# A change to a kernel

A Trainium2 kernel in raw Bass. Each change is traced through the code before it is run; then its result is given, and at the end why.

## The inputs

From the reference program:

~~~python
D_MODEL = 1024
BATCH = 1
SEQ = 4096
DEPTH = 1
CHUNK = 64
D_MIX = D_MODEL
D_SSM = D_MIX // 2
SSM_GROUP = 16
SSM_GROUPS = D_SSM // SSM_GROUP
SSM_STATE = 64
D_ATTN = D_MIX - D_SSM
HEAD_DIM = 64
N_Q_HEADS = D_ATTN // HEAD_DIM
N_KV_HEADS = 2
Q_PER_KV = N_Q_HEADS // N_KV_HEADS
WINDOW = 128
WINDOW_CHUNKS = WINDOW // CHUNK
NUM_BUCKETS = 32
MAX_DISTANCE = 128
RMS_EPS = 1e-6
NEG_INF = -1e30
KV_WIDTH = N_KV_HEADS * HEAD_DIM
SPLITS = (D_SSM, 2 * D_SSM, 2 * D_SSM + D_ATTN, 2 * D_SSM + D_ATTN + KV_WIDTH, 2 * D_SSM + D_ATTN + 2 * KV_WIDTH)
D_IN = 2 * D_SSM + D_ATTN + 2 * KV_WIDTH + D_ATTN
kernel_name = "hymba_s5_swa_sink_hybrid"
_drawn_inputs = setup_inputs
def setup_inputs(seed: int = 0) -> dict:
    key = jax.random.key(seed)
    ks = jax.random.split(key, 18)
    f32 = jnp.float32
    nrm = lambda k, shp, sc: jax.random.normal(k, shp, f32) * sc
    x = jax.random.normal(ks[0], (BATCH, SEQ, D_MODEL), f32)
    norm_g = 1.0 + nrm(ks[1], (DEPTH, D_MODEL), 0.02)
    w_in = nrm(ks[2], (DEPTH, D_MODEL, D_IN), D_MODEL ** -0.5)
    ssm_lambda_re = -0.5 + nrm(ks[3], (DEPTH, SSM_GROUPS, SSM_STATE), 0.01)
    ssm_lambda_im = (jnp.pi * jnp.arange(SSM_STATE, dtype=f32))[None, None, :] + nrm(ks[4], (DEPTH, SSM_GROUPS, SSM_STATE), 0.01)
    ssm_log_dt = jax.random.uniform(ks[5], (DEPTH, SSM_GROUPS), f32, math.log(1e-3), math.log(1e-1))
    ssm_b_re = nrm(ks[6], (DEPTH, SSM_GROUPS, SSM_STATE, SSM_GROUP), (2 * SSM_GROUP) ** -0.5)
    ssm_b_im = nrm(ks[7], (DEPTH, SSM_GROUPS, SSM_STATE, SSM_GROUP), (2 * SSM_GROUP) ** -0.5)
    ssm_c_re = nrm(ks[8], (DEPTH, SSM_GROUPS, SSM_GROUP, SSM_STATE), SSM_STATE ** -0.5)
    ssm_c_im = nrm(ks[9], (DEPTH, SSM_GROUPS, SSM_GROUP, SSM_STATE), SSM_STATE ** -0.5)
    ssm_d = nrm(ks[10], (DEPTH, D_SSM), 1.0)
    ssm_glu_w = nrm(ks[11], (DEPTH, D_SSM, D_SSM), D_SSM ** -0.5)
    ssm_glu_b = nrm(ks[12], (DEPTH, D_SSM), 0.01)
    attn_sinks = nrm(ks[13], (DEPTH, N_Q_HEADS), 0.5)
    rel_bias = nrm(ks[14], (NUM_BUCKETS, N_Q_HEADS), 0.1)
    w_out = nrm(ks[15], (DEPTH, D_MIX, D_MODEL), D_MIX ** -0.5)
    final_norm_g = 1.0 + nrm(ks[16], (D_MODEL,), 0.02)
    return {"x": x, "norm_g": norm_g, "w_in": w_in,
            "ssm_lambda_re": ssm_lambda_re, "ssm_lambda_im": ssm_lambda_im, "ssm_log_dt": ssm_log_dt,
            "ssm_b_re": ssm_b_re, "ssm_b_im": ssm_b_im, "ssm_c_re": ssm_c_re, "ssm_c_im": ssm_c_im,
            "ssm_d": ssm_d, "ssm_glu_w": ssm_glu_w, "ssm_glu_b": ssm_glu_b,
            "attn_sinks": attn_sinks, "rel_bias": rel_bias, "w_out": w_out, "final_norm_g": final_norm_g}
def setup_inputs(seed=0):
    import zlib
    import numpy as np
    out = dict(_drawn_inputs(seed))
    spreads = {}
    factors = {'norm_g': 8.0,
     'ssm_lambda_re': 64.0,
     'ssm_lambda_im': 32.072,
     'ssm_log_dt': 33.352,
     'ssm_b_re': 45.496,
     'ssm_b_im': 45.56,
     'ssm_c_re': 45.312,
     'ssm_c_im': 45.736,
     'ssm_glu_b': 64.0,
     'attn_sinks': 8.0,
     'rel_bias': 8.0,
     'final_norm_g': 8.198}
    for name, (base, spread) in spreads.items():
        noise = np.random.default_rng([zlib.crc32(name.encode()), seed]).standard_normal(out[name].shape)
        drawn = base * np.exp(spread * noise) if base else spread * noise
        out[name] = __import__('jax').numpy.asarray(drawn.astype(out[name].dtype))
    for name, factor in factors.items():
        out[name] = (out[name] * factor).astype(out[name].dtype)
    return out
~~~

## The kernel

This version passes the check below. Parts that the changes do not touch are left out, as marked.

~~~python
import math
from contextlib import ExitStack
import numpy as np
import concourse.bass as bass
from concourse import mybir
F32 = mybir.dt.float32
F16 = mybir.dt.float16
I32 = mybir.dt.int32
ALU = mybir.AluOpType
ACT = mybir.ActivationFunctionType
AX = mybir.AxisListType.X
ABSMAX = bass.bass_isa.ReduceOp.absmax
ds = bass.ds
P = 128
SEQ, D = 4096, 1024
KT = D // P
D_SSM, GROUP, STATE = 512, 16, 64
# ... lines 18 to 24 left out
U0, GS0, Q0, K0, V0, GA0 = 0, 512, 1024, 1536, 1664, 1792
# ... lines 26 to 42 left out
class Chain:
    def __init__(self, eng, sem, base=0):
        self.eng, self.sem, self.base, self.n = eng, sem, base, 0
    def link(self, ins):
        self.n += 1
        ins.then_inc(self.sem, 1)
        self.eng.wait_ge(self.sem, self.base + self.n)
class Layer:
# ... lines 51 to 62 left out
    def sb(self, ctx, name, shape, dt=F32):
        return ctx.enter_context(self.nc.sbuf_tensor(f"{self.stage}_{name}", shape, dt))
    def ps(self, ctx, name, shape, dt=F32):
        return ctx.enter_context(self.nc.psum_tensor(f"{self.stage}_{name}", shape, dt))
    def sem(self, ctx, *names):
        got = [ctx.enter_context(self.nc.semaphore(f"{self.stage}_{n}")) for n in names]
        return got if len(got) > 1 else got[0]
    def build(self):
        self.stage = "all"
        with ExitStack() as ctx:
            self.ident = self.sb(ctx, "ident", [P, P])
            self.theta_hi = self.sb(ctx, "theta_hi", [P, GROUPS])
            self.theta_lo = self.sb(ctx, "theta_lo", [P, GROUPS])
            self.rho = self.sb(ctx, "rho", [P, GROUPS])
            self.bias_all = self.sb(ctx, "bias_all", [P, 2, 4, P])
            self.bias_first = self.sb(ctx, "bias_first", [P, 2, 4, P])
            self.sink = self.sb(ctx, "sink", [P, 8])
            self.minus_half = self.sb(ctx, "minus_half", [P, 1])
            with ExitStack() as wctx:
                self.w_parts = self.sb(wctx, "w_parts", [P, KT + 2, D_IN])
# ... lines 83 to 88 stand in the diff
            self.attention()
            self.ssm_scan()
            self.out_projection()
    def preparation(self):
        nc, i, self.stage = self.nc, self.i, "preparation"
        with ExitStack() as ctx:
            sb = lambda n, s: self.sb(ctx, n, s)
            H2 = P // 2
            spare = self.w_parts[:, 0:2, :].rearrange("p a m -> p (a m)")
# ... lines 98 to 114 left out
            w_in = sb("w_in_ssm", [P, 2, 4, 2, P])
            kpad = sb("kpad", [GROUP, GROUPS, (2 * STEP - 1) * GROUP])
            skip = sb("skip", [GROUP, GROUPS])
            skip_eye = sb("skip_eye", [GROUP, GROUPS, GROUP])
            table = sb("table", [BUCKETS, HEADS])
            hot = sb("hot", [BUCKETS, LINE])
            line = sb("line", [HEADS, LINE])
# ... lines 122 to 128 stand in the diff
            k_ps = self.ps(ctx, "k_ps", [P, 2, 4, P])
            line_ps = self.ps(ctx, "line_ps", [P, 512])
            loaded, c_loaded, ident_set, ident_ready, dt_ready, decay_ready, reduced, trig_ready, dve, pool = self.sem(
                ctx, "loaded", "c_loaded", "ident_set", "ident_ready", "dt_ready", "decay_ready", "reduced",
                "trig_ready", "dve", "pool")
            ct_done, c_ready, pw_ready, g_ready, ca_ready, bb_ready, wt_done, w_copied, w_swapped, k_done, k_copied = \
                self.sem(ctx, "ct_done", "c_ready", "pw_ready", "g_ready", "ca_ready", "bb_ready", "wt_done", "w_copied",
                         "w_swapped", "k_done", "k_copied")
            kpad_ready, w2_ready, stored, arg_ready = self.sem(ctx, "kpad_ready", "w2_ready", "stored", "arg_ready")
            w_stored = [self.sem(ctx, f"w_stored{n}") for n in range(2)]
# ... lines 139 to 157 stand in the diff
                def load(dst, src, sem=loaded):
                    sp.dma_start(dst, src).then_inc(sem, 16)
                    n_loads[0] += 1
                with nc.allow_non_contiguous_dma(reason="small transposed parameters"):
                    for half in (slice(0, H2), slice(H2, P)):
                        load(s("lre")[half], i["ssm_lambda_re"][0].rearrange("g p -> p g"))
                        load(s("lim")[half], i["ssm_lambda_im"][0].rearrange("g p -> p g"))
# ... lines 165 to 175 left out
                    sp.dma_start(gain[:, :], i["norm_g"][0].rearrange("(k p) -> p k", p=P)).then_inc(g_loaded, 16)
                sp.dma_start(table[:, :], i["rel_bias"]).then_inc(bias_loaded, 16)
                sp.dma_start(hot[:, :], i["one_hot"]).then_inc(bias_loaded, 16)
                for k in range(KT):
                    sp.dma_start(self.w_parts[:, k + 2, :], w_rows[k]).then_inc(w_loaded[k], 16)
# ... lines 181 to 193 left out
                for kv in range(2):
                    for r in range(2):
                        rows = slice(64 * r, 64 * r + 64)
                        for e, c0, key, n in ((1, 0, 0, P), (0, 0, 64, 64), (0, 64, 0, 64)):
                            src = bass.AP(self.lines.tensor, self.lines.offset + (kv * 4 + r) * CHUNK * LINE + 63 + key,
                                          [[LINE - 1, 64], [2 * CHUNK * LINE, 2], [1, n]])
                            sp.dma_start(self.bias_all[rows, kv, 2 * e:2 * e + 2, c0:c0 + n], src).then_inc(bias_in, 16)
# ... lines 201 to 208 left out
                sp.wait_ge(w2_ready, 1)
# ... lines 210 to 221 left out
            def _(act):
                act.wait_ge(loaded, 16 * n_loads[0])
                nc.scalar.activation(s("dt"), s("ldt"), ACT.Exp).then_inc(dt_ready, 1)
                act.wait_ge(arg_ready, 1)
                nc.scalar.activation(s("mag"), s("decay"), ACT.Exp).then_inc(decay_ready, 1)
                act.wait_ge(reduced, 1)
                nc.scalar.activation(s("sin"), s("ang"), ACT.Sin)
                nc.scalar.activation(s("sin_half"), s("ang"), ACT.Sin, scale=0.5).then_inc(trig_ready, 1)
                for q in range(GROUPS // 4):
                    act.wait_ge(wt_done, q + 1)
# ... lines 232 to 246 stand in the diff
                tt = lambda o, a, b, op: c.link(nc.vector.tensor_tensor(o, a, b, op))
                ts = lambda o, a, x, y, op0, op1: c.link(nc.vector.tensor_scalar(o, a, x, y, op0, op1))
                stt = lambda o, a, x, b, op0, op1: c.link(nc.vector.scalar_tensor_tensor(
                    out=o, in0=a, scalar=x, in1=b, op0=op0, op1=op1))
                M, A, S = ALU.mult, ALU.add, ALU.subtract
                nc.vector.memset(self.minus_half[:, :], -0.5)
                nc.vector.memset(zeros[:, :], 0.0).then_inc(zeroed, 1)
# ... lines 254 to 266 left out
                ts(s("whole"), s("turns"), ROUND, ROUND, A, S)
# ... lines 268 to 273 left out
                ts(s("whole"), s("t8"), ROUND, ROUND, A, S)
                tt(s("t8"), s("t8"), s("whole"), S)
                ts(self.theta_hi[:, :], s("t8"), ROUND / 2 ** 14, ROUND / 2 ** 14, A, S)
                tt(self.theta_lo[:, :], s("t8"), self.theta_hi[:, :], S)
# ... lines 278 to 297 left out
                tt(s("a"), s("a"), s("b"), S)
# ... lines 299 to 301 left out
                for l in range(1, STEP):
                    tt(s("a"), pw[:, l, 0], pw[:, 1, 0], M)
                    tt(s("b"), pw[:, l, 1], pw[:, 1, 1], M)
                    tt(pw[:, l + 1, 0], s("a"), s("b"), S)
# ... lines 306 to 318 left out
                tt(bbs[:, :, :], bbs[:, :, :], tv[:, :, :], S)
# ... lines 320 to 332 left out
                for q in range(GROUPS // 4):
                    v.wait_ge(w_loaded[q], 16)
                    nc.vector.tensor_reduce(most[:, q:q + 1], self.w_parts[:, q + 2, :], AX, ALU.max,
                                            apply_absolute_value=True).then_inc(most_ready, 1)
# ... lines 337 to 344 left out
                v.wait_ge(g_loaded, 16)
                v.wait_ge(most_ready, KT)
                nc.vector.tensor_tensor(most[:, :], most[:, :], gain[:, :], M).then_inc(gained, 1)
                v.wait_ge(gained, 1)
                nc.vector.tensor_reduce(top[:, 0:1], most[:, :], AX, ALU.max, apply_absolute_value=True).then_inc(top_ready, 1)
                v.wait_ge(ident_ready, 1)
                tt(skip_eye[:, :, :], self.ident[0:GROUP, 0:GROUP].unsqueeze(1).to_broadcast([GROUP, GROUPS, GROUP]),
                   skip[:, :].unsqueeze(2).to_broadcast([GROUP, GROUPS, GROUP]), M)
                v.wait_ge(k_copied, GROUPS // 4)
                tap0 = kpad[:, :, (STEP - 1) * GROUP:STEP * GROUP]
                nc.vector.tensor_tensor(tap0, tap0, skip_eye[:, :, :], A).then_inc(kpad_ready, 1)
                v.wait_ge(all_ready, 1)
                ts(top[:, 2:3].bitcast(I32), top[:, 1:2].bitcast(I32), 0x7F800000, None, ALU.bitwise_and, ALU.bypass)
# ... lines 358 to 364 stand in the diff
                nc.vector.tensor_copy(self.bias_first[:, :, :, :], self.bias_all[:, :, :, :]).then_inc(bias_ready, 1)
# ... lines 366 to 381 stand in the diff
                nc.gpsimd.memset(self.ident[:, :], 0.0).then_inc(ident_set, 1)
                g.wait_ge(ident_set, 1)
                nc.gpsimd.affine_select(out=self.ident[:, :], in_=self.ident[:, :], compare_op=ALU.not_equal, fill=1.0,
                                        base=0, pattern=[[-1, P]], channel_multiplier=1).then_inc(ident_ready, 1)
                g.wait_ge(pw_ready, 1)
                for t in range(STEP):
                    c.link(nc.gpsimd.tensor_tensor(w2[:, :, t, :], c2[:, :, :], over_h(pw[:, t + 1, 0]), ALU.mult))
                    c.link(nc.gpsimd.tensor_tensor(tp[:, :, :], c1[:, :, :], over_h(pw[:, t + 1, 1]), ALU.mult))
                    if t < STEP - 1:
                        c.link(nc.gpsimd.tensor_tensor(w2[:, :, t, :], w2[:, :, t, :], tp[:, :, :], ALU.subtract))
                nc.gpsimd.tensor_tensor(w2[:, :, t, :], w2[:, :, t, :], tp[:, :, :], ALU.subtract).then_inc(w2_ready, 1)
                g.wait_ge(top_ready, 1)
                nc.gpsimd.partition_all_reduce(top[:, 1:2], top[:, 0:1], P, ABSMAX).then_inc(all_ready, 1)
            @block.tensor
            def _(pe):
                pe.wait_ge(ident_ready, 1)
                pe.wait_ge(c_loaded, 64)
                for v in range(2):
                    for a in range(4):
                        last = nc.tensor.transpose(ct_ps[:, v, a, :], c_nat[:, v, a, :], self.ident[:, :])
                last.then_inc(ct_done, 1)
# ... lines 403 to 405 left out
                for q in range(GROUPS // 4):
                    if q >= 2:
                        pe.wait_ge(w_swapped, q - 1)
                    for a in range(4):
                        last = nc.tensor.transpose(in_ps[:, q % 2, a, :],
                                                   g_in[:, 4 * q + a].rearrange("p j h -> p (j h)"), self.ident[:, :])
                    last.then_inc(wt_done, 1)
# ... lines 413 to 416 left out
                    for a in range(4):
                        g = 4 * q + a
                        last = nc.tensor.matmul(k_ps[0:GROUP, q % 2, a, :], bb[:, g, :],
                                                ca[:, g, 0:STEP, :].rearrange("p l h -> p (l h)"), start=True, stop=True)
                    last.then_inc(k_done, 1)
    def in_projection(self):
        nc, i, self.stage = self.nc, self.i, "in_projection"
        BLK, TILES = 512, 4
# ... lines 425 to 429 left out
        first_column = {"gs": GS0, "q": Q0, "k": K0, "ga": GA0}
# ... lines 431 to 433 left out
        ACCS = 3
        seen = {"d": 0, "a": 0}
        nth = []
        for e, _, _ in order:
            nth.append(seen[e])
            seen[e] += 1
        per = {"d": ND, "a": NA}
# ... lines 441 to 447 stand in the diff
            q_stage = self.sb(ctx, "q_stage", [P, BLK // CHUNK, 4, CHUNK])
            q_stored = self.sem(ctx, "q_stored")
            stage = {e: self.sb(ctx, f"stage_{e}", [P, 2, BLK]) for e in "da"}
            t_ps = self.ps(ctx, "t_ps", [P, 2, KT, P])
            acc = self.ps(ctx, "acc", [P, ACCS, 512])
            x_loaded = [self.sem(ctx, f"x_loaded{n}") for n in range(2)]
            squares, mean_ready, rstd_ready, xs_ready, t_done, hi_ready, lo_ready, acc_done = self.sem(
# ... lines 455 to 467 stand in the diff
                                        ALU.mult, ALU.add).then_inc(mean_ready, 1)
            def pool_scale(g, T, par):
                g.wait_ge(mean_ready, T + 1)
                nc.gpsimd.tensor_tensor(stat[:, par, 2:3], stat[:, par, 1:2], self.minus_half[:, :], ALU.pow).then_inc(rstd_ready, 1)
                g.wait_ge(rstd_ready, T + 1)
                g.wait_ge(t_done, T + 1)
                nc.gpsimd.tensor_tensor(xs[:, par, :], x_in[:, par, :], stat[:, par, 2:3].to_broadcast([P, D]),
                                        ALU.mult).then_inc(xs_ready, 1)
            def pe_transposes(pe, T, par):
                pe.wait_ge(xs_ready, T + 3)
                pe.wait_ge(lo_ready, T + 1)
                for k in range(KT):
                    last = nc.tensor.transpose(t_ps[:, par, k, :], xs[:, par, k * P:(k + 1) * P], self.ident[:, :])
                last.then_inc(t_done, 1)
            def act_hi(act, T, par, t, bp):
                act.wait_ge(t_done, T + 3)
                nc.scalar.copy(x_hi[:, bp, :, t * P:(t + 1) * P], t_ps[:, par]).then_inc(hi_ready, 1)
            def dve_lo(v, T, par, t, bp):
# ... lines 486 to 494 stand in the diff
                for bp in range(2):
                    body(NB - 2 + bp, bp, bp == 0)
            block = ctx.enter_context(nc.Block())
            @block.sync
            def _(sp):
                sp.sem_inc(q_stored, 16)
                for e in "da":
                    for n in range(2):
                        sp.sem_inc(stored[e][n], 16)
                def body(b, bp, more):
                    pos = b * BLK
                    for n, (e, kind, col) in enumerate(order):
                        if more and n % 4 == 0 and n < 16:
                            load_x(sp, (b + 1) * TILES + n // 4, n // 4 % 2)
                        if kind == "q" and col < Q - 1:
# ... lines 510 to 512 left out
                        if kind == "q":
                            sp.dma_start(self.q_t[:, ds(b * (BLK // CHUNK), BLK // CHUNK)],
                                         q_stage[:, :, :, :]).then_inc(q_stored, 16)
                            continue
                        if kind == "k":
                            dst = self.k_t[:, ds(pos + CHUNK, BLK)]
                        elif kind == "u":
                            dst = self.u_rows[ds(pos + col * P, P), :]
                        elif kind == "v":
                            dst = self.v_rows[ds(pos + CHUNK, BLK), :].rearrange("(t p) d -> p t d", p=P)
                            src = src.rearrange("p (t d) -> p t d", t=TILES)
# ... lines 524 to 530 stand in the diff
                    sp.wait_ge(stored["a"][n], 16 + 16 * NB * NA // 2)
# ... lines 532 to 540 stand in the diff
                            act.wait_ge(acc_done, len(order) * b + n + 1)
                            act.wait_ge(stored["a"][nth[n] % 2], 16 * (b * (NA // 2) + nth[n] // 2 + 1))
                            nc.scalar.activation(stage["a"][:, nth[n] % 2, :], acc[:, n % ACCS, :], ACT.Silu,
                                                 scale=self.unscale[:, 0:1]).then_inc(moved["a"], 1)
                        if more and n < 16:
                            t = n // 4
                            T = (b + 1) * TILES + t
                            if n % 4 == 1:
# ... lines 549 to 562 stand in the diff
                            v.wait_ge(acc_done, len(order) * b + n + 1)
                            if kind == "q":
                                if col == 0:
                                    v.wait_ge(q_stored, 16 * (b + 1))
                                nc.vector.tensor_scalar(q_stage[:, :, col, :],
                                                        acc[:, n % ACCS, :].rearrange("p (c x) -> p c x", x=CHUNK),
                                                        self.unscale[:, 1:2], None, ALU.mult).then_inc(moved["d"], 1)
                            else:
                                v.wait_ge(stored["d"][nth[n] % 2], 16 * (b * ((ND - Q) // 2) + (nth[n] - Q) // 2 + 1))
                                nc.vector.tensor_scalar(stage["d"][:, nth[n] % 2, :], acc[:, n % ACCS, :],
                                                        self.unscale[:, 0:1], None, ALU.mult).then_inc(moved["d"], 1)
                        if more and n < 16:
                            t = n // 4
                            T = (b + 1) * TILES + t
                            if n % 4 == 1:
# ... lines 578 to 584 stand in the diff
                def body(b, bp, more):
# ... lines 586 to 592 stand in the diff
                def body(b, bp, more):
                    pe.wait_ge(lo_ready, TILES * (b + 1) + 2)
                    for n, (e, kind, col) in enumerate(order):
                        p = n - ACCS
                        if p >= 0:
                            pe.wait_ge(moved[order[p][0]], per[order[p][0]] * (b + 1) + nth[p] + 1)
                        else:
                            p += len(order)
                            pe.wait_ge(moved[order[p][0]], per[order[p][0]] * b + nth[p] + 1)
                        out = acc[:, n % ACCS, :]
                        parts = ((x_hi, self.w_hi), (x_hi, self.w_lo), (x_lo, self.w_hi))
                        steps = [(k, x, w) for k in range(KT) for x, w in parts]
                        if kind == "v":
                            for t in range(TILES):
                                for m, (k, x, w) in enumerate(steps):
                                    last = nc.tensor.matmul(out[:, t * P:(t + 1) * P], x[:, bp, k, t * P:(t + 1) * P],
                                                            w[:, k, V0:V0 + P], start=m == 0, stop=m == len(steps) - 1)
                        else:
                            for m, (k, x, w) in enumerate(steps):
                                if kind == "u":
                                    lhs, rhs = x[:, bp, k, col * P:(col + 1) * P], w[:, k, U0:U0 + 512]
                                else:
                                    c0 = first_column[kind] + col * P
                                    lhs, rhs = w[:, k, c0:c0 + P], x[:, bp, k, :]
                                last = nc.tensor.matmul(out, lhs, rhs, start=m == 0, stop=m == len(steps) - 1)
# ... lines 618 to 624 stand in the diff
        with ExitStack() as ctx:
            q = self.sb(ctx, "q", [P, 4, 2, 4, CHUNK])
            kw = self.sb(ctx, "kw", [P, 4, 2, P])
            vw = self.sb(ctx, "vw", [P, 4, 2, P])
            gate = self.sb(ctx, "gate", [P, 4, 4, P])
            s = self.sb(ctx, "s", [P, 4, 8, P])
            pt = self.sb(ctx, "pt", [P, 2, 2, 512])
# ... lines 632 to 643 left out
            def pipeline(eng, step):
                for n in range(8):
                    step(n, n % 4, n)
                with eng.Fori(2, PAIRS // 4) as j:
# ... lines 648 to 678 left out
            def _(pe):
                def step(n, slot, at):
                    par = slot % 2
                    if has(at, 0):
# ... lines 683 to 685 left out
                        for kv in range(2):
                            rows = slice(64 * kv, 64 * kv + 64)
                            for e in range(2):
                                for pair in range(2):
                                    c = (2 * e + pair) * P
                                    last = nc.tensor.matmul(s_ps[:, par, kv, c:c + P],
                                                            q[rows, slot, e, 2 * pair:2 * pair + 2, :].rearrange("p r x -> p (r x)"),
                                                            kw[rows, slot, e, :], start=True, stop=True)
                        last.then_inc(scored, 1)
                    if has(at, 2):
# ... lines 696 to 698 left out
                        for e in range(2):
                            for kv in range(2):
                                for pair in range(2):
                                    last = nc.tensor.transpose(pt_ps[:, e, (2 * kv + pair) * P:(2 * kv + pair + 1) * P],
                                                               s[:, (slot + 2) % 4, 4 * kv + 2 * e + pair, :], self.ident[:, :])
                        last.then_inc(p_turned, 1)
                    if has(at, 3):
# ... lines 706 to 710 left out
                        for e in range(2):
                            for kv in range(2):
                                last = nc.tensor.matmul(o_ps[64 * kv:64 * kv + 64, o, 256 * e:256 * e + 256],
                                                        vw[:, from_slot, e, 64 * kv:64 * kv + 64],
                                                        pt[:, o, e, 256 * kv:256 * kv + 256], start=True, stop=True)
                        last.then_inc(valued, 1)
                pipeline(pe, step)
            @block.vector
            def _(v):
                nc.vector.tensor_scalar(minus_sink[:, :], self.sink[:, :], -1.0, None, ALU.mult).then_inc(negated, 1)
                v.wait_ge(negated, 1)
                def step(n, slot, at):
                    par = slot % 2
                    mx, low, shift, _ = (m[:, slot, r, :] for r in range(4))
                    if has(at, 0):
# ... lines 726 to 734 left out
                        nc.vector.scalar_tensor_tensor(out=low, in0=mx, scalar=-1.0, in1=minus_sink[:, :], op0=ALU.mult,
# ... lines 736 to 745 left out
                    if has(at, 4):
                        v.wait_ge(valued, n - 3)
                        out = self.y_attn[:, :, ds((n - 4) * P, P)].rearrange("p r (e x) -> p e r x", e=2)
                        for e in range(2):
                            last = nc.vector.tensor_tensor(
                                out[:, e], o_ps[:, par, 256 * e:256 * e + 256].rearrange("p (r x) -> p r x", r=4),
                                gate[:, slot, :, 64 * e:64 * e + 64], ALU.mult)
                        last.then_inc(gated, 1)
# ... lines 754 to 756 left out
            def _(act):
                def step(n, slot, at):
# ... lines 759 to 764 left out
                    if has(at, 0):
                        act.wait_ge(sink_shift, n + 1)
                        nc.scalar.activation(m[:, slot, 2, :], m[:, slot, 2, :], ACT.Exp)
                        for c in range(8):
                            last = nc.scalar.activation(s[:, slot, c, :], s[:, slot, c, :], ACT.Exp, bias=m[:, slot, 1, c:c + 1],
                                                        accum_out=m[:, slot, 3, c:c + 1])
                        last.then_inc(powered, 1)
                pipeline(act, step)
            @block.gpsimd
            def _(g):
                def step(n, slot, at):
                    if has(at, 1):
                        before = (slot + 3) % 4
                        g.wait_ge(inv_ready, n)
                        nc.gpsimd.tensor_tensor(s[:, before], s[:, before],
                                                m[:, before, 0, :].unsqueeze(2).to_broadcast([P, 8, P]), ALU.mult).then_inc(normed, 1)
                pipeline(g, step)
    def ssm_scan(self):
        nc, i, self.stage = self.nc, self.i, "ssm_scan"
        BLKS = NCH // P
        with ExitStack() as ctx:
            u = self.sb(ctx, "u", [P, GROUPS, NCH])
            kk = self.sb(ctx, "kk", [P, NCH])
            with ExitStack() as tctx:
# ... lines 789 to 808 left out
                def halves(eng, body):
                    with eng.Fori(0, BLKS // 2) as h:
                        for bp in range(2):
                            body(h, bp)
                @block.tensor
                def _(pe):
# ... lines 815 to 817 left out
                    def body(h, bp):
                        pe.wait_ge(grouped_a, h * 2 + bp + 1)
                        pe.wait_ge(grouped_d, h * 2 + bp + 1)
                        for q in range(8):
                            pe.wait_ge(moved_a if q % 2 == 0 else moved_d, h * 8 + bp * 4 + q // 2 + 1)
                            for a in range(4):
                                g = 4 * q + a
                                last = nc.tensor.transpose(t_ps[:, q % 4, a * P:(a + 1) * P],
                                                           grouped[:, g].rearrange("p j h -> p (j h)"), self.ident[:, :])
                            last.then_inc(turned, 1)
                    halves(pe, body)
                def mover(eng, which, copy, sem, sem_grouped):
                    def body(h, bp):
                        eng.wait_ge(rows_in[bp], 16 * (h + 1))
                        eng.wait_ge(turned, h * 16 + bp * 8 + 1)
# ... lines 833 to 836 left out
                        for q in range(which, 8, 2):
                            eng.wait_ge(turned, h * 16 + bp * 8 + q + 2)
                            copy(u[:, 4 * q:4 * q + 4, ds((h * 2 + bp) * P, P)],
                                 t_ps[:, q % 4, :].rearrange("p (a k) -> p a k", a=4)).then_inc(sem, 1)
                    halves(eng, body)
                    eng.wait_ge(sem, 2 + 4 * BLKS)
# ... lines 843 to 868 left out
            def pipeline(eng, step):
                for n in range(4):
                    step(n, n % 4, n)
                with eng.Fori(1, GROUPS // 4 - 1) as j:
# ... lines 873 to 918 left out
            def _(act):
                def wind(n, par):
                    nc.scalar.activation(t1[:, par, :], kk[:, :], ACT.Copy, scale=self.theta_hi[:, ds(n, 1)]).then_inc(wound, 1)
                wind(0, 0)
                def step(n, slot, at):
# ... lines 924 to 928 left out
                    if has(at, 0):
# ... lines 930 to 934 left out
                        nc.scalar.activation(sin[:, par, :], t3[:, par, :], ACT.Sin, scale=6.2831845)
                        nc.scalar.activation(half[:, :], t3[:, par, :], ACT.Sin, scale=math.pi).then_inc(half_sin, 1)
                        act.wait_ge(half_sin, n + 1)
                        nc.scalar.activation(half[:, :], half[:, :], ACT.Square).then_inc(squared, 1)
                        act.wait_ge(squared, n + 1)
                        nc.scalar.activation(cos[:, par, :], half[:, :], ACT.Copy, scale=-2.0, bias=1.0).then_inc(trig, 1)
# ... lines 941 to 948 left out
            def _(v):
                def step(n, slot, at):
                    par = slot % 2
                    if has(at, 0):
# ... lines 953 to 955 left out
                        nc.vector.tensor_scalar(t2[:, :], t1[:, par, :], ROUND, ROUND, ALU.add, ALU.subtract).then_inc(whole1, 1)
                        v.wait_ge(whole1, n + 1)
                        nc.vector.tensor_tensor(t1[:, par, :], t1[:, par, :], t2[:, :], ALU.subtract).then_inc(frac, 1)
                        v.wait_ge(frac, n + 1)
                        nc.vector.scalar_tensor_tensor(out=t1[:, par, :], in0=kk[:, :], scalar=self.theta_lo[:, ds(n, 1)],
                                                       in1=t1[:, par, :], op0=ALU.mult, op1=ALU.add).then_inc(angle, 1)
                        v.wait_ge(angle, n + 1)
                        nc.vector.tensor_scalar(t2[:, :], t1[:, par, :], ROUND, ROUND, ALU.add, ALU.subtract).then_inc(whole2, 1)
# ... lines 964 to 966 left out
                        nc.vector.tensor_tensor(t3[:, par, :], t1[:, par, :], t2[:, :], ALU.subtract).then_inc(wrapped, 1)
                    if has(at, 1):
# ... lines 969 to 973 left out
                        nc.vector.tensor_tensor(zc[:, :], b_ps[:, o, 0, :], cos[:, o, :], ALU.mult).then_inc(rotated, 1)
                        nc.vector.tensor_tensor(zs[:, :], b_ps[:, o, 1, :], sin[:, o, :], ALU.mult).then_inc(rotated, 1)
# ... lines 976 to 980 left out
                        nc.vector.tensor_tensor_scan(z[:, o, :], self.rho[:, ds(n - 1, 1)].to_broadcast([P, NCH]), zc[:, :],
                                                     0.0, ALU.mult, ALU.add).then_inc(scanned, 1)
                pipeline(v, step)
            @block.gpsimd
            def _(g):
# ... lines 986 to 989 left out
                def step(n, slot, at):
                    o = (slot + 1) % 2
                    if has(at, 1):
# ... lines 993 to 995 left out
                        nc.gpsimd.tensor_tensor(pc[:, o, 1:], z[:, o, :], cos[:, o, :], ALU.mult)
                        nc.gpsimd.tensor_tensor(psn[:, o, 1:], z[:, o, :], sin[:, o, :], ALU.mult).then_inc(spread, 1)
                pipeline(g, step)
    def out_projection(self):
        nc, i, self.stage = self.nc, self.i, "out_projection"
        BLK = 512
        NB = SEQ // BLK
        KB = BLK // STEP
        with ExitStack() as ctx:
            w_out = self.sb(ctx, "w_out", [P, KT, D])
            glu_w = self.sb(ctx, "glu_w", [P, 4, D_SSM])
            glu_b = self.sb(ctx, "glu_b", [P, 4])
            fg = self.sb(ctx, "fg", [P, D])
# ... lines 1009 to 1012 left out
            cat = self.sb(ctx, "cat", [P, 2, KT, BLK])
            x_in = self.sb(ctx, "x_in", [P, 2, D])
            res = self.sb(ctx, "res", [P, 2, D])
            stat = self.sb(ctx, "stat", [P, 2, 4])
# ... lines 1017 to 1028 left out
            def pipeline(eng, step):
                for n in (0, 1):
                    step(n, n % 2, n)
                with eng.Fori(1, NB // 2) as j:
# ... lines 1033 to 1039 left out
            def _(sp):
# ... lines 1041 to 1055 left out
                for r in range(4):
                    for kv in range(2):
                        row = D_SSM + (kv * 4 + r) * HD
                        sp.dma_start(w_out[64 * kv:64 * kv + 64, 4 + r, :], i["w_out"][0][row:row + HD, :]).then_inc(w_loaded, 16)
                sp.dma_start(fg[:, :], i["final_norm_g"].partition_broadcast(P)).then_inc(w_loaded, 16)
                def step(n, par, at):
# ... lines 1062 to 1066 left out
                    if has(at, 1):
                        for t in range(4):
                            T = (n - 1) * 4 + t
                            if at != 1 or t >= 2:
                                sp.wait_ge(final, T - 1)
                            sp.dma_start(x_in[:, t % 2, :], x_rows[ds(T, 1)].rearrange("a p d -> p (a d)")).then_inc(
# ... lines 1073 to 1083 left out
            def _(pe):
                pe.wait_ge(w_loaded, 16 * W_LOADS)
                def step(n, par, at):
                    if has(at, 0):
                        pe.wait_ge(y_ready, 4 * (n + 1))
                        for mo in range(4):
                            if at != 0 or mo >= 2:
                                pe.wait_ge(sig_ready, 4 * n + mo - 1)
                            for k in range(4):
                                last = nc.tensor.matmul(g_ps[:, mo % 2, :], glu_w[:, k, mo * P:(mo + 1) * P], y[:, par, k, :],
                                                        start=k == 0, stop=k == 3)
                            last.then_inc(glu_done, 1)
                    if has(at, 1):
                        pe.wait_ge(cat_ready, 4 * n)
                        pe.wait_ge(attn_copied, n)
                        for t in range(4):
                            T = (n - 1) * 4 + t
                            if at != 1 or t >= 2:
                                pe.wait_ge(summed, T - 1)
                            for half in range(2):
                                for k in range(KT):
                                    last = nc.tensor.matmul(o_ps[:, t % 2, half, :], cat[:, 1 - par, k, t * P:(t + 1) * P],
                                                            w_out[:, k, half * 512:half * 512 + 512], start=k == 0, stop=k == KT - 1)
                            last.then_inc(out_done, 1)
                pipeline(pe, step)
            @block.scalar
            def _(act):
                act.wait_ge(w_loaded, 16 * W_LOADS)
                def step(n, par, at):
# ... lines 1113 to 1126 left out
                    if has(at, 1):
                        for t in range(4):
                            T = (n - 1) * 4 + t
# ... lines 1130 to 1133 left out
                            nc.scalar.activation(res[:, t % 2, :], x_in[:, t % 2, :], ACT.Square,
                                                 accum_out=stat[:, t % 2, 0:1]).then_inc(squared, 1)
                pipeline(act, step)
            @block.vector
            def _(v):
                v.wait_ge(w_loaded, 16 * W_LOADS)
                def step(n, par, at):
                    if has(at, 0):
# ... lines 1142 to 1144 left out
                        for mo in range(4):
                            v.wait_ge(sig_ready, 4 * n + mo + 1)
                            nc.vector.tensor_tensor(cat[:, par, mo, :], sig[:, mo % 2, :], y[:, par, mo, :],
                                                    ALU.mult).then_inc(sig_used, 1)
                            v.wait_ge(sig_used, 4 * n + mo + 1)
                            nc.vector.tensor_tensor(cat[:, par, mo, :], cat[:, par, mo, :], gate[:, mo, :],
                                                    ALU.mult).then_inc(cat_ready, 1)
                    if has(at, 1):
                        for t in range(4):
                            T = (n - 1) * 4 + t
# ... lines 1155 to 1157 left out
                            nc.vector.tensor_tensor(x_in[:, tp, :], o_ps[:, tp].rearrange("p a b -> p (a b)"), x_in[:, tp, :],
                                                    ALU.add).then_inc(summed, 1)
                            v.wait_ge(squared, T + 1)
                            nc.vector.tensor_scalar(stat[:, tp, 1:2], stat[:, tp, 0:1], 1.0 / D, EPS, ALU.mult,
                                                    ALU.add).then_inc(mean_ready, 1)
                            v.wait_ge(rstd_ready, T + 1)
                            nc.vector.scalar_tensor_tensor(out=res[:, tp, :], in0=x_in[:, tp, :], scalar=stat[:, tp, 2:3],
                                                           in1=fg[:, :], op0=ALU.mult, op1=ALU.mult).then_inc(final, 1)
                pipeline(v, step)
            @block.gpsimd
            def _(g):
                def step(n, par, at):
# ... lines 1170 to 1173 left out
                    if has(at, 1):
                        for t in range(4):
                            g.wait_ge(mean_ready, (n - 1) * 4 + t + 1)
                            nc.gpsimd.tensor_tensor(stat[:, t % 2, 2:3], stat[:, t % 2, 1:2], self.minus_half[:, :],
# ... lines 1178 to 1181 left out
def kernel(**inputs):
# ... lines 1183 to 1188 left out
    for name, a in given.items():
        arrays[f"in_{name}"] = a
        ins[name] = nc.dram_tensor(f"in_{name}", a.shape, mybir.dt.from_np(a.dtype), kind="ExternalInput").ap()
    out = nc.dram_tensor("out_0", (1, SEQ, D), F32, kind="ExternalOutput").ap()
# ... lines 1193 to 1195 left out
~~~

## The check

Each version is built for the chip and then run in the instruction-level simulator with its race detector on. The run must end, and the outputs must be finite and agree with the reference within bounds. A version can fail by a data race, a semaphore race, a deadlock, NaN or inf, wrong values, a read of memory that it has not written, or a refusal by the build. The simulator fills memory that was never written with NaN and refuses most reads of bytes that still belong to an earlier tile.

## Change 1, to the kernel above

~~~diff
--- before.py
+++ after.py
@@ -83,6 +83,7 @@
                 parts = self.w_parts[:, :, :].bitcast(F16)
                 self.w_hi, self.w_lo = parts[:, :, 0:D_IN], parts[:, :, D_IN:]
                 self.unscale = self.sb(wctx, "unscale", [P, 2])
+                self.gain_scaled = self.sb(wctx, "gain_scaled", [P, KT])
                 self.preparation()
                 self.in_projection()
             self.y_attn = self.sb(ctx, "y_attn", [P, 4, SEQ])
@@ -122,7 +123,6 @@
             zeros = sb("zeros", [P, P])
             gain = sb("gain", [P, KT])
             most = sb("most", [P, KT])
-            gain_scaled = sb("gain_scaled", [P, KT])
             top = sb("top", [P, 4])
             ct_ps = self.ps(ctx, "ct_ps", [P, 2, 4, P])
             in_ps = self.ps(ctx, "in_ps", [P, 2, 4, P])
@@ -139,19 +139,13 @@
             bias_loaded, line_done, line_ready, lines_out, bias_in, bias_ready, zeroed, padded, masked = self.sem(
                 ctx, "bias_loaded", "line_done", "line_ready", "lines_out", "bias_in", "bias_ready", "zeroed", "padded",
                 "masked")
-            g_loaded, most_ready, gained, top_ready, all_ready, scale_ready, hi_ready, lo_ready = self.sem(
-                ctx, "g_loaded", "most_ready", "gained", "top_ready", "all_ready", "scale_ready", "hi_ready", "lo_ready")
+            g_loaded, most_ready, gained, top_ready, all_ready, scale_ready = self.sem(
+                ctx, "g_loaded", "most_ready", "gained", "top_ready", "all_ready", "scale_ready")
             w_loaded = [self.sem(ctx, f"w_loaded{k}") for k in range(KT)]
             w_rows = i["w_in"][0].rearrange("(k p) m -> k p m", p=P)
             n_loads = [0]
             def over_h(x):
                 return x.unsqueeze(2).to_broadcast(wide)
-            def column_parts():
-                same = lambda a, b: (lambda x: x[:, a:b],) * 2
-                def heads(a, kv):
-                    return (lambda x: x[:, a + kv * 256:a + kv * 256 + 256].rearrange("p (r d) -> p r d", r=4),
-                            lambda x: x[:, a:a + 512].rearrange("p (r v d) -> p v r d", v=2, r=4)[:, kv])
-                return same(U0, Q0), heads(Q0, 0), heads(Q0, 1), same(K0, GA0), heads(GA0, 0), heads(GA0, 1)
             block = ctx.enter_context(nc.Block())
             @block.sync
             def _(sp):
@@ -232,15 +226,6 @@
                     if q >= 2:
                         act.wait_ge(w_stored[q % 2], 16 * (q // 2))
                     nc.scalar.copy(w_in[:, q % 2, :, 0, :], in_ps[:, q % 2]).then_inc(w_copied, 1)
-                act.wait_ge(w2_ready, 1)
-                act.wait_ge(scale_ready, 1)
-                for k in range(KT):
-                    if k >= 2:
-                        act.wait_ge(lo_ready, k - 1)
-                    for frm, to in column_parts():
-                        last = nc.scalar.activation(to(self.w_hi[:, k, :]), frm(self.w_parts[:, k + 2, :]), ACT.Identity,
-                                                    scale=gain_scaled[:, k:k + 1])
-                    last.then_inc(hi_ready, 1)
             @block.vector
             def _(v):
                 c = Chain(v, dve)
@@ -358,7 +343,7 @@
                 ts(top[:, 2:3], top[:, 2:3], 2.0 ** -100, None, ALU.max, ALU.bypass)
                 c.link(nc.vector.reciprocal(top[:, 3:4], top[:, 2:3]))
                 ts(top[:, 3:4], top[:, 3:4], 2.0 ** 14, None, M, ALU.bypass)
-                nc.vector.tensor_scalar(gain_scaled[:, :], gain[:, :], top[:, 3:4], None, M).then_inc(scale_ready, 1)
+                nc.vector.tensor_scalar(self.gain_scaled[:, :], gain[:, :], top[:, 3:4], None, M).then_inc(scale_ready, 1)
                 ts(self.unscale[:, 0:1], top[:, 2:3], 2.0 ** -19, None, M, ALU.bypass)
                 ts(self.unscale[:, 1:2], top[:, 2:3], 2.0 ** -22, None, M, ALU.bypass)
                 v.wait_ge(bias_in, 16 * 12)
@@ -366,16 +351,7 @@
                 v.wait_ge(bias_ready, 1)
                 nc.vector.memset(self.bias_first[:, :, 0:2, 64:128], NEG_INF).then_inc(masked, 1)
                 v.wait_ge(masked, 1)
-                for k in range(KT):
-                    v.wait_ge(hi_ready, k + 1)
-                    if k >= 2:
-                        v.wait_ge(lo_ready, k - 1)
-                    for frm, to in column_parts():
-                        last = nc.vector.scalar_tensor_tensor(out=to(self.w_lo[:, k, :]), in0=frm(self.w_parts[:, k + 2, :]),
-                                                              scalar=gain_scaled[:, k:k + 1], in1=to(self.w_hi[:, k, :]),
-                                                              op0=M, op1=S)
-                    last.then_inc(lo_ready, 1)
-                v.wait_ge(lo_ready, KT)
+                v.wait_ge(scale_ready, 1)
             @block.gpsimd
             def _(g):
                 c = Chain(g, pool)
@@ -441,7 +417,7 @@
         with ExitStack() as ctx:
             x_in = self.sb(ctx, "x_in", [P, 2, D])
             xs = self.sb(ctx, "xs", [P, 2, D])
-            junk = self.sb(ctx, "junk", [P, D])
+            junk = self.sb(ctx, "junk", [P, 2, D])
             stat = self.sb(ctx, "stat", [P, 2, 4])
             x_hi = self.sb(ctx, "x_hi", [P, 2, KT, BLK], F16)
             x_lo = self.sb(ctx, "x_lo", [P, 2, KT, BLK], F16)
@@ -455,13 +431,42 @@
                 ctx, "squares", "mean_ready", "rstd_ready", "xs_ready", "t_done", "hi_ready", "lo_ready", "acc_done")
             moved = {e: self.sem(ctx, f"moved_{e}") for e in "da"}
             stored = {e: [self.sem(ctx, f"stored_{e}{n}") for n in range(2)] for e in "da"}
+            w_hi_ready, w_lo_ready = self.sem(ctx, "w_hi_ready", "w_lo_ready")
             x_rows = i["x"][0].rearrange("(t p) d -> t p d", p=P)
+            def column_parts():
+                same = lambda a, b: (lambda x: x[:, a:b],) * 2
+                def heads(a, kv):
+                    return (lambda x: x[:, a + kv * 256:a + kv * 256 + 256].rearrange("p (r d) -> p r d", r=4),
+                            lambda x: x[:, a:a + 512].rearrange("p (r v d) -> p v r d", v=2, r=4)[:, kv])
+                return same(U0, Q0), heads(Q0, 0), heads(Q0, 1), same(K0, GA0), heads(GA0, 0), heads(GA0, 1)
+            def split_hi(act, k):
+                if k >= 2:
+                    act.wait_ge(w_lo_ready, k - 1)
+                for frm, to in column_parts():
+                    last = nc.scalar.activation(to(self.w_hi[:, k, :]), frm(self.w_parts[:, k + 2, :]), ACT.Identity,
+                                                scale=self.gain_scaled[:, k:k + 1])
+                last.then_inc(w_hi_ready, 1)
+            def split_lo(v, k):
+                v.wait_ge(w_hi_ready, k + 1)
+                if k >= 2:
+                    v.wait_ge(w_lo_ready, k - 1)
+                for frm, to in column_parts():
+                    last = nc.vector.scalar_tensor_tensor(out=to(self.w_lo[:, k, :]), in0=frm(self.w_parts[:, k + 2, :]),
+                                                          scalar=self.gain_scaled[:, k:k + 1], in1=to(self.w_hi[:, k, :]),
+                                                          op0=ALU.mult, op1=ALU.subtract)
+                last.then_inc(w_lo_ready, 1)
+            START = [("first", 0), ("first", 1), ("split", 0), ("split", 1), ("second", 0), ("first", 2), ("split", 2),
+                     ("split", 3), ("second", 1), ("first", 3), ("split", 4), ("split", 5), ("second", 2), ("split", 6),
+                     ("second", 3), ("split", 7)]
+            def start(steps):
+                for kind, n in START:
+                    steps[kind](n)
             def load_x(sp, T, par):
                 sp.wait_ge(xs_ready, T + 1)
                 sp.dma_start(x_in[:, par, :], x_rows[ds(T, 1)].rearrange("a p d -> p (a d)")).then_inc(x_loaded[par], 16)
             def act_square(act, T, par, h):
                 act.wait_ge(x_loaded[par], 16 * (h + 1))
-                nc.scalar.activation(junk[:, :], x_in[:, par, :], ACT.Square, accum_out=stat[:, par, 0:1]).then_inc(squares, 1)
+                nc.scalar.activation(junk[:, par, :], x_in[:, par, :], ACT.Square, accum_out=stat[:, par, 0:1]).then_inc(squares, 1)
             def dve_mean(v, T, par):
                 v.wait_ge(squares, T + 1)
                 nc.vector.tensor_scalar(stat[:, par, 1:2], stat[:, par, 0:1], 1.0 / D / X_SCALE ** 2, EPS / X_SCALE ** 2,
@@ -486,9 +491,7 @@
                 v.wait_ge(hi_ready, T + 1)
                 nc.vector.tensor_tensor(x_lo[:, bp, :, t * P:(t + 1) * P], t_ps[:, par], x_hi[:, bp, :, t * P:(t + 1) * P],
                                         ALU.subtract).then_inc(lo_ready, 1)
-            def blocks(eng, prologue, body):
-                for T in range(TILES):
-                    prologue(T)
+            def blocks(eng, body):
                 with eng.Fori(0, NB // 2 - 1) as j:
                     for bp in range(2):
                         body(j * 2 + bp, bp, True)
@@ -524,7 +527,9 @@
                         else:
                             dst = {"gs": self.gs_t, "ga": self.ga_t}[kind][col, :, ds(pos, BLK)]
                         sp.dma_start(dst, src).then_inc(stored[e][nth[n] % 2], 16)
-                blocks(sp, lambda T: load_x(sp, T, T % 2), body)
+                for T in range(TILES):
+                    load_x(sp, T, T % 2)
+                blocks(sp, body)
                 sp.wait_ge(q_stored, 16 + 16 * NB)
                 for n in range(2):
                     sp.wait_ge(stored["d"][n], 16 + 16 * NB * (ND - Q) // 2)
@@ -532,9 +537,9 @@
             @block.scalar
             def _(act):
                 act.sem_inc(moved["a"], NA)
-                def prologue(T):
-                    act_square(act, T, T % 2, T // 2)
-                    act_hi(act, T, T % 2, T, 0)
+                start({"first": lambda T: act_square(act, T, T % 2, T // 2),
+                       "split": lambda k: split_hi(act, k),
+                       "second": lambda T: act_hi(act, T, T % 2, T, 0)})
                 def body(b, bp, more):
                     for n, (e, kind, col) in enumerate(order):
                         if e == "a":
@@ -549,14 +554,14 @@
                                 act_square(act, T, t % 2, (b + 1) * 2 + t // 2)
                             if n % 4 == 3:
                                 act_hi(act, T, t % 2, t, 1 - bp)
-                blocks(act, prologue, body)
+                blocks(act, body)
             @block.vector
             def _(v):
                 v.sem_inc(moved["d"], ND)
                 v.sem_inc(lo_ready, 2)
-                def prologue(T):
-                    dve_mean(v, T, T % 2)
-                    dve_lo(v, T, T % 2, T, 0)
+                start({"first": lambda T: dve_mean(v, T, T % 2),
+                       "split": lambda k: split_lo(v, k),
+                       "second": lambda T: dve_lo(v, T, T % 2, T, 0)})
                 def body(b, bp, more):
                     for n, (e, kind, col) in enumerate(order):
                         if e == "d":
@@ -578,7 +583,7 @@
                                 dve_mean(v, T, t % 2)
                             if n % 4 == 3:
                                 dve_lo(v, T, t % 2, t, 1 - bp)
-                blocks(v, prologue, body)
+                blocks(v, body)
             @block.gpsimd
             def _(g):
                 g.sem_inc(xs_ready, 2)
@@ -586,7 +591,9 @@
                     if more:
                         for t in range(TILES):
                             pool_scale(g, (b + 1) * TILES + t, t % 2)
-                blocks(g, lambda T: pool_scale(g, T, T % 2), body)
+                for T in range(TILES):
+                    pool_scale(g, T, T % 2)
+                blocks(g, body)
             @block.tensor
             def _(pe):
                 pe.sem_inc(t_done, 2)
@@ -618,7 +625,10 @@
                         last.then_inc(acc_done, 1)
                         if more and n % 4 == 3 and n < 16:
                             pe_transposes(pe, (b + 1) * TILES + n // 4, n // 4 % 2)
-                blocks(pe, lambda T: pe_transposes(pe, T, T % 2), body)
+                for T in range(TILES):
+                    pe_transposes(pe, T, T % 2)
+                pe.wait_ge(w_lo_ready, KT)
+                blocks(pe, body)
     def attention(self):
         nc, i, self.stage = self.nc, self.i, "attention"
         PAIRS = SEQ // P
~~~

### Trace

**Step 1. The hunks, in order.**
- `gain_scaled` `[P, KT]` moves from `preparation` to `wctx` as `self.gain_scaled`, 32 bytes per partition.
- `hi_ready` and `lo_ready` leave `preparation`. `column_parts` moves to `in_projection`.
- The scalar queue of `preparation` loses its waits on `w2_ready` and `scale_ready` and the eight hi splits. The vector queue loses the eight lo splits and gains `v.wait_ge(scale_ready, 1)`.
- `junk` becomes `[P, 2, D]`, indexed by `par`.
- New semaphores `w_hi_ready` and `w_lo_ready`, new helpers `split_hi` and `split_lo`, and the `START` list.
- `blocks` loses its prologue. Sync, Pool and PE run theirs inline, while scalar and vector run `START`. PE gains `pe.wait_ge(w_lo_ready, KT)`.

**Step 2. The removed waits of `preparation`.** Rows 0 and 1 of `w_parts` are the `spare` area, so `act.wait_ge(w2_ready, 1)` plausibly guarded them against Pool temporaries. Could `split_hi(0)` now overwrite live bytes? It runs in the later Block, and the printed sync queue still has `sp.wait_ge(w2_ready, 1)` before the first Block can end. Pool's last op signals `all_ready`, for which vector waits. The final stores' waits are in left-out lines, but the old act code wrote row 0 after only `w2_ready` and `scale_ready`; the new start is later than both.

**Step 3. Who writes `self.gain_scaled` before its first read?** The vector `tensor_scalar` with `.then_inc(scale_ready, 1)` does, and vector then executes `v.wait_ge(scale_ready, 1)` before leaving the Block. The reads in `split_hi` and `split_lo` use the same name. The `unscale` writes go through `ts`, hence through `Chain.link`, which waits for each. The weights themselves were waited for by `v.wait_ge(w_loaded[q], 16)` for q = 0 to 7, with `GROUPS // 4` = 8 = `KT`.

**Step 4. Row overlap during the split.** Split k reads fp32 row k+2 and writes the fp16 halves of row k. `split_hi(2)` destroys row 2, source of split 0. It waits `w_lo_ready >= 1`, so `split_lo(0)` has finished, and that op had waited `w_hi_ready >= 1`. A middle trip, k = 5, overwrites row 5, source of split 3, after `w_lo_ready >= 4`. The last, k = 7, overwrites row 7, source of split 5, after `>= 6`. `split_lo(k)` writes the other half of row k behind `w_hi_ready >= k+1` and its own wait at k-1. For k = 0 and 1 the destination rows are no split's source. Only the last of six ops increments; the Trainium skill gives ScalarE and VectorE strict FIFO queues, and vector reads only after the last op's completion increment.

**Step 5. Does the interleaving deadlock?** Initial values: `xs_ready` 2, `t_done` 2, `lo_ready` 2.
- Act `sq0`, `sq1` need the first loads only (`load_x` waits 1 and 2). Vector means follow, and Pool 0 and 1 need `t_done` 1 and 2.
- Splits 0 and 1 need only each other. PE transposes 0 and 1 need `xs_ready` 3 and 4, `lo_ready` 1 and 2. Then `t_done` reaches 4.
- Act `hi0` needs `t_done` 3; vector `lo0` needs `hi_ready` 1 and makes `lo_ready` 3.
- `sq2` needs load 2, which needs `xs_ready` 3 from Pool 0. Splits 2 and 3 on act need `w_lo_ready` 1 and 2, already produced by vector.
- PE 2 needs `xs_ready` 5 (Pool 2, after mean 2 and `t_done` 3) and `lo_ready` 3. All these precede act's `hi2`, which needs `t_done` 5.
- `sq3` needs load 3 and `xs_ready` 4. Splits 4 and 5 need `w_lo_ready` 3 and 4, from vector splits 2 and 3, earlier in vector's list.
- `hi3` needs `t_done` 6: PE 3 needs `lo_ready` 4 (`lo1`) and Pool 3, which needs mean 3. Split 6 needs 5, split 7 needs 6.

Both queues use one list and every backward wait points to an earlier entry. No cycle exists.

**Step 6. Is `squares` or `mean_ready` now ambiguous?** `sq0` and `sq1` run without a wait on each other, so `squares` may be 2 when vector waits for 1. All increments come from one in-order queue, so value 1 always means `sq0`, and 2 means both. The same holds for `mean_ready`. `x_loaded[0]` gets its second DMA only after `xs_ready` 3, which follows the first landing, so two DMAs never share it in flight.

**Step 7. Buffers with deeper run-ahead.** With a single `junk`, `sq0` and `sq1` would write the same bytes with nothing between them; `junk[:, par, :]` separates them. `sq2` reuses half 0 after load 2, Pool 0, mean 0 and `squares` 1, so `sq0` is complete. `stat[:, 0, 0:1]` is rewritten by `sq2` after mean 0 for the same reason. `stat[:, 0, 1:2]` is rewritten by mean 2, which needs `squares` 3 and thus Pool 0 finished. `xs[:, 0]` is rewritten by Pool 2 after `t_done` 3. In the body, T = 4 waits `x_loaded[0]` at 16·3 = 48, while the start gave 32, so the next load supplies it.

**Step 8. PSUM.** Each `t_ps` parity is 8·128·4 = 4096 bytes, two banks. While PE transposes tile 1 into parity 1, act and vector read parity 0. Within a tile `hi_ready` orders vector after act. PE 2 needs `lo_ready` 3, so both readers of parity 0 are finished. The three `acc` banks are separate.

**Step 9. First weight matmuls.** PE passes `pe.wait_ge(w_lo_ready, KT)`, that is 8, only after `split_lo(7)`, which itself followed `w_hi_ready` 8. Both weight halves are complete. The body also waits for `lo_ready` 6, which is four tiles plus 2.

**Step 10. Legality and space.** The moved ops keep their SBUF operands, dtypes and engines. `D_IN` is 2304, so `w_parts` is 92160 bytes; `x_in`, `xs` and `junk` are 24576, `x_hi` and `x_lo` 32768, `q_stage` and the stages 16384. With about 9 KiB of constants the sum is near 171 KiB, well below about 208 KiB.

**Step 11. Weighing.** No fault was found. The riskiest new access is `split_hi(k)` overwriting row k while vector may still read it as a source; `act.wait_ge(w_lo_ready, k - 1)` closes it, and `pe.wait_ge(w_lo_ready, KT)` guards the consumers. The arithmetic is unchanged. The left-out end of `preparation`'s sync queue is the residual doubt. The forecast is that the version passes.

Verdict before the run: it passes the check (chance of passing: 91 in 100).

### Result

The version passed the check.

## Why change 1 passed

A near version failed with a data race:

~~~text
RaceCondition: Single-core race (core 0)
WRITE(in_projection_junk) without proper synchronization with prior op WRITE(in_projection_junk) which is Activation instruction #13, but this WRITE is only synchronized with Activation instructions through #12.
Prior Instruction I-1125 : ACT Activation wait:S[in_projection_x_loaded0]>=16 out=[dt.float32@in_projection_junk_set:[[1024, 128], [1, 1024]], dt.float32@in_projection_stat_set:[[8, 128], [1, 1]]] in=[dt.float32@in_projection_x_in_set:[[2048, 128], [1, 1024]], 0, 1, 0] func=ActivationFunctionType.Square  update:S[in_projection_squares]++1
[cut]
~~~

From that version to this one:

~~~diff
--- before.py
+++ after.py
@@ -418,5 +418,5 @@
             x_in = self.sb(ctx, "x_in", [P, 2, D])
             xs = self.sb(ctx, "xs", [P, 2, D])
-            junk = self.sb(ctx, "junk", [P, D])
+            junk = self.sb(ctx, "junk", [P, 2, D])
             stat = self.sb(ctx, "stat", [P, 2, 4])
             x_hi = self.sb(ctx, "x_hi", [P, 2, KT, BLK], F16)
@@ -467,5 +467,5 @@
             def act_square(act, T, par, h):
                 act.wait_ge(x_loaded[par], 16 * (h + 1))
-                nc.scalar.activation(junk[:, :], x_in[:, par, :], ACT.Square, accum_out=stat[:, par, 0:1]).then_inc(squares, 1)
+                nc.scalar.activation(junk[:, par, :], x_in[:, par, :], ACT.Square, accum_out=stat[:, par, 0:1]).then_inc(squares, 1)
             def dve_mean(v, T, par):
                 v.wait_ge(squares, T + 1)
~~~

The new `START` list begins `("first", 0), ("first", 1)`, so the scalar queue issues two `act_square` calls with no wait on the first one's completion. The old prologue had `act_hi` between them. Its `act.wait_ge(t_done, T + 3)` followed transposes, Pool scaling, `dve_mean` and therefore `squares`.

In the near version both squares wrote the whole of `junk[:, :]`. The message names `I-1125`, a Square waiting for `in_projection_x_loaded0` at 16, whose output covers all 1024 columns of `in_projection_junk`. That is `act_square` for tile 0. The second WRITE is cut off; likely it is tile 1, which waits only for `x_loaded[1]`. It is synchronized through Activation instruction #12, not #13. The rule, taken from the message, is that a second Activation write of the same bytes needs proof that the first completed, even though both are on the same engine.

`junk[:, par, :]` gives the pair disjoint halves. Half 0 is reused by tile 2 only after its load, which waits `xs_ready` 3. Pool's tile 0 gives that, after mean 0 and `squares` 1. Half 1 follows the same path for tile 3 through `xs_ready` 4.

On a chip. No chip run of this version is shown, and a pass in the simulator leaves that open.

The trace in hindsight. The forecast was right. Step 7 decided it: it named the single `junk` hazard between `sq0` and `sq1` and closed both the split and the later reuse. Steps 4, 5 and 9 closed the row overwrite, the order of waits and the first weight read; their thresholds recount correctly. Step 2 rested partly on left-out lines: what uses `spare`, and the end of `preparation`'s sync queue. The pass settles that doubt for the checker only.

To carry over. When reordering a prologue brings two same-engine operations together, check even their throwaway outputs for a shared write that the removed interleaving used to order. If the buffer is doubled, trace the waits that lead to the reuse of each half.
